# A change to a kernel

A Trainium2 kernel in raw Bass. Each change is traced through the code before it is run; then its result is given, and at the end why.

## The inputs

From the reference program:

~~~python
D_MODEL = 1024
BATCH = 1
SEQ = 512
DEPTH = 1
MIX_WIDTH = D_MODEL
GLA_HEADS = 4
GLA_DV = MIX_WIDTH // 2 // GLA_HEADS
GLA_DK = GLA_DV // 2
GLA_GATE_RANK = 16
GLA_GATE_NORM = 16.0
GLA_CHUNK = 64
SWA_HEAD_DIM = 64
SWA_Q_HEADS = MIX_WIDTH // 2 // SWA_HEAD_DIM
SWA_KV_HEADS = 2
SWA_BLOCK = 128
SWA_WINDOW = 128
REL_BUCKETS = 32
REL_MAX_DIST = 128
D_FF = 4 * D_MODEL
NORM_EPS = 1e-6
COL_SIZES = (
    GLA_HEADS * GLA_DK,
    GLA_HEADS * GLA_DK,
    GLA_HEADS * GLA_DV,
    GLA_HEADS * GLA_DV,
    2 * GLA_GATE_RANK,
    SWA_Q_HEADS * SWA_HEAD_DIM,
    SWA_KV_HEADS * SWA_HEAD_DIM,
    SWA_KV_HEADS * SWA_HEAD_DIM,
)
IN_COLS = int(sum(COL_SIZES))
SPLITS = [int(s) for s in np.cumsum(COL_SIZES)[:-1]]
DEPTH_2 = 2
HEAD_DIM = 64
Q_HEADS = 8
KV_HEADS = 2
GROUP = Q_HEADS // KV_HEADS
ATTN_WIDTH = Q_HEADS * HEAD_DIM
KV_WIDTH = KV_HEADS * HEAD_DIM
WINDOW = 128
BLOCK = 128
POOL_WIDTH = D_MODEL - ATTN_WIDTH
POOL_WINDOWS = (2, 4, 8, 16)
CONV_K = 31
def setup_inputs(seed=0):
    out = dict(first_inputs(seed))
    for name, value in second_inputs(seed + 1).items():
        if name != "x":
            out[name + "_2"] = value
    return out
def setup_inputs(seed=0):
    import zlib
    import numpy as np
    out = dict(_drawn_inputs(seed))
    spreads = {}
    factors = {'gla_norm': 2.888,
     'swa_sink': 64.0,
     'norm_mix_post': 2.937,
     'norm_mlp_pre': 10.244,
     'norm_mlp_post': 13.203,
     'a_sinks_2': 24.874,
     'c_dw_b_2': 15.511,
     'c_ln_b_2': 48.02,
     'pre_norm_2': 2.671,
     'post_norm_2': 11.351,
     'b_pool_scale_2': 3.141,
     'c_ln_g_2': 18.327}
    for name, (base, spread) in spreads.items():
        noise = np.random.default_rng([zlib.crc32(name.encode()), seed]).standard_normal(out[name].shape)
        drawn = base * np.exp(spread * noise) if base else spread * noise
        out[name] = __import__('jax').numpy.asarray(drawn.astype(out[name].dtype))
    for name, factor in factors.items():
        out[name] = (out[name] * factor).astype(out[name].dtype)
    return out
~~~

## The kernel

This version passes the check below. Parts that the changes do not touch are left out, as marked.

~~~python
import numpy as np
import concourse.bass as bass
from concourse import mybir
from contextlib import ExitStack
F32 = mybir.dt.float32
F32R = mybir.dt.float32r
I32 = mybir.dt.int32
ALU = mybir.AluOpType
ACT = mybir.ActivationFunctionType
AX = mybir.AxisListType
P = 128
TOK = 512
NBLK = TOK // P
D = 1024
KT = D // P
# ... lines 16 to 31 left out
PAIRED = 5
# ... lines 33 to 35 left out
DVE_TAPS = 18
ACT_TAPS = TAPS - DVE_TAPS
ADDS = ACT_TAPS - 1
TURN_TILES, TURN_CHUNKS = 4, 6
GATE_AT = (2, 5)
TURN_WORK = (((0, 0), (9, 1)), ((3, 2), (12, 3)), ((12, 4),), ((9, 5),))
TURN_AB = {0: 0, 1: 1, 3: 2, 4: 3}
# ... lines 43 to 45 left out
C_WIN, C_WOUT, C_UP0, C_DN0, C_UP1, C_DN1 = 0, 10, 14, 22, 30, 38
C_AIN, C_ABOUT, C_CAB, C_COUT, C_END = 46, 55, 59, 71, 75
E_WOUT, E_UP0, E_DN0, E_UP1, E_DN1 = 19, 27, 43, 51, 67
E_AIN, E_ABOUT, E_CAB, E_COUT = 75, 93, 101, 125
# ... lines 50 to 84 left out
class Chain:
    def __init__(self, eng, sem):
        self.eng, self.sem, self.n, self.reg, self.per = eng, sem, 0, None, 0
    def link(self, ins):
        self.n += 1
        ins.then_inc(self.sem, 1)
        self.eng.wait_ge(self.sem, self.n if self.reg is None else self.reg * self.per + self.n)
# ... lines 92 to 96 left out
def block_kernel(nc, a, out):
    ctx = ExitStack()
    with ctx:
# ... lines 100 to 112 left out
        resid = sb("resid", [P, KT, TOK])
        act_hi = sb("act_hi", [P, KT, TOK], F32R)
        act_lo = sb("act_lo", [P, KT, TOK], F32R)
        R = sb("R", [P, TOK])
# ... lines 117 to 133 left out
        o1 = m1("o1", [P, KT, TOK])
# ... lines 135 to 150 left out
        v1_tok = sA("v1_tok", [P, NBLK, P])
# ... lines 152 to 166 left out
        x_tok = at("x_tok", [P, NBLK, D], arena)
        relw = at("relw", [33, 8], arena + 4 * NBLK * D)
        hot = at("hot", [33, 512], arena + 4 * NBLK * D + 32)
        relF = at("relF", [8, 512], arena + 4 * NBLK * D + 32 + 2048)
        vec_rows = at("vec_rows", [V_N, P], arena + 4 * NBLK * D + 32 + 4096)
# ... lines 172 to 179 left out
        o2 = eA("o2", [P, KT, TOK])
# ... lines 181 to 184 left out
        v2_tok = eA("v2_tok", [P, NBLK, P])
# ... lines 186 to 196 left out
        pooled = eA("pooled", [P, 4, TOK])
        ty_e = at("ty_e", [P, 2, TOK], eA.pos[0])
        wcnt = at("wcnt", [P, 4, 16], eA.pos[0] + 4096)
        cA = arena_alloc(arena + 4 * KT * TOK)
        conv = cA("conv", [P, KT, TOK])
        gate = cA("gate", [P, KT, TOK])
        glu = cA("glu", [P, 2, CPAD + TOK])
        ab = cA("ab", [P, 2, TOK])
        taps = cA("taps", [P, KT, TAPS])
        tapw = cA("tapw", [P, TURN_TILES, TAPS + 1])
        prod = cA("prod", [P, 4, TOK])
        pacc = cA("pacc", [P, TOK])
# ... lines 209 to 215 stand in the diff
        psT = ctx.enter_context(nc.psum_tensor("psT", [P, 2, 512], F32))
        ps6 = ctx.enter_context(nc.psum_tensor("ps6", [P, 512], F32))
# ... lines 218 to 224 left out
        evac_done = sem("evac_done")
        x_in = [sem(f"x_in{b}") for b in range(NBLK)]
# ... lines 227 to 242 left out
        resid_done = sem("resid_done")
# ... lines 244 to 248 left out
        r_done = sem("r_done")
        ty_done = sem("ty_done")
# ... lines 251 to 268 left out
        o_done = sem("o_done")
# ... lines 270 to 309 left out
        ob_done = sem("ob_done")
        silu2_done = sem("silu2_done")
        taps_in = sem("taps_in")
        sig_done = sem("sig_done")
# ... lines 314 to 335 left out
        def kst(d, t):
            return o1[:, 2 * t + d, :].rearrange("p (b n) -> p b n", b=NBLK)
        def attention_unit(k, work):
# ... lines 339 to 342 left out
            return steps + work + ([("pv", k - 1)] if 1 <= k <= STEPS else [])
        def half_tiles(c):
            return [("tile", c, j, h) for j in range(2) for h in range(2)]
        def first_steps(c):
            return [("pair", c), ("evacuate", c, 0), ("evacuate", c, 1), ("split", c + 2),
                    ("evacuate", c + 1, 0), ("evacuate", c + 1, 1), ("split", c + 3),
                    ("tile", c + 2, 0), ("tile", c + 2, 1)]
        def mixer1_steps():
            steps = first_steps(0)
            steps += [("keys_values", 0), ("split", 4), ("tile", 3, 1)]
            k = 0
            for c in (4, 5, 6, 7, 8):
                for m, half in enumerate(half_tiles(c)[:2 if c == 8 else 4]):
                    work = [half]
                    if m == 0:
                        work.insert(0, ("split_hi", c + 1))
                    if m == 1:
                        work.insert(0, ("split_lo", c + 1))
                    if c in (6, 7) and m % 2:
                        work.append(("gla_values", 2 * (c - 6) + m // 2))
                    if 4 <= k <= 16:
                        if k >= 7 and k % 3 == 1:
                            work.append(("gla_keys", (k - 7) // 3))
                        if k <= 15:
                            work.append((("gla_gate", "gla_decay", "gla_scaled")[(k - 4) % 3], (k - 4) // 3))
                    steps += attention_unit(k, work)
                    k += 1
            rest = half_tiles(8)[2:] + half_tiles(9)
            steps += [("gla_dS", 0), rest[0], ("split_hi", 10), rest[1], ("split_lo", 10), ("gla_dS", 1), rest[2],
                      ("gla_A", 0), rest[3], ("gla_A", 1), ("gla_out", 0), rest[4],
                      ("gla_A", 2), ("gla_out", 1), ("gla_sum", 0), rest[5],
                      ("gla_A", 3), ("gla_out", 2), ("gla_sum", 1), ("attention_halves", 0),
                      ("gla_out", 3), ("gla_sum", 2)]
            return steps
        def mixer2_steps():
# ... lines 378 to 380 left out
            for c in (49, 50, 51, 52, 53):
                for m, half in enumerate(half_tiles(c)):
                    work = [half]
                    if m == 0:
                        work.insert(0, ("split_hi", c + 1))
                    if m == 1:
# ... lines 387 to 392 stand in the diff
            steps += [("split", 55), ("tile", 54, 0), ("tile", 54, 1), ("pool_out", 0)]
            return steps
        def window(layer, n):
            kbs = [b for b in (range(n - 1, n + 2) if layer == 0 else range(n - 1, n + 1)) if 0 <= b < NBLK]
# ... lines 397 to 399 left out
        QH, KH, KX, VT, VTOK, OO = (qs1, q2), (k1, k2), (k1x, k2x), (v1, v2), (v1_tok, v2_tok), (o1, o2)
# ... lines 401 to 405 left out
        def mixer_tile(c, j):
            if c < C_WOUT:
                e = 2 * c + j if c < 3 else (6 if c == 3 else 2 * c - 1 + j)
                return e, 2 + j if c == 1 else (0 if c == 3 else j)
# ... lines 410 to 417 stand in the diff
                sp.wait_ge(lo_done, c - 1)
            def load(slot, w, n0, rows0=0, width=CW):
                rows = w[rows0:rows0 + D, :].rearrange("(k p) n -> p k n", p=P)
                for kk in (slice(0, KT // 2), slice(KT // 2, KT)):
                    sp.dma_start(raw[:, slot, kk, 0:width], rows[:, kk, bass.ds(n0, width)])\
                      .then_inc(raw_ready[slot], 16)
            def load_plain(w, c0, n, n0=0):
                with sp.Fori(0, n // 2) as i:
                    for s in range(2):
                        wait_slot(i * 2 + (c0 + s))
                        load((c0 + s) % 2, w, i * (2 * CW) + (n0 + s * CW))
            w_in, w_out, w_up, w_down = a["w_in"][0], a["w_out"][0], a["w_up"][0], a["w_down"][0]
# ... lines 430 to 435 stand in the diff
                load_plain(w_up, cu, 8, half * FF // 2)
                with sp.Fori(0, 4) as i:
# ... lines 438 to 446 left out
            with sp.Fori(0, 2) as i:
                for s in range(TURN_CHUNKS):
                    slot = (C_CAB + s) % 2
                    wait_slot(i * TURN_CHUNKS + (C_CAB + s))
                    if s in GATE_AT:
                        load(slot, c_w_in, i * (2 * CW) + (2 * D + CW * GATE_AT.index(s)))
                        continue
                    for g in range(2):
                        sp.dma_start(raw[:, slot, :, g * P:(g + 1) * P],
                                     ab_cols[:, :, bass.ds(i * (TURN_TILES * P) + (g * D + TURN_AB[s] * P), P)])\
                          .then_inc(raw_ready[slot], 16)
            load_plain(a["c_w_out_2"][0], C_COUT, 4)
            for f in range(2 * NBLK):
                sp.wait_ge(fo_done[f % 2], f // 2 + 1)
                sp.dma_start(out[0, (f // 2) * P:(f // 2 + 1) * P, (f % 2) * 512:(f % 2 + 1) * 512],
                             o_tok[:, f, :]).then_inc(out_done, 16)
            sp.wait_ge(out_done, 16 * 2 * NBLK)
        @block.tensor
        def _(pe):
# ... lines 466 to 469 left out
            def w_tiles(slot, k, j):
                return w_hi[:, slot, k, j * P:(j + 1) * P], w_lo[:, slot, k, j * P:(j + 1) * P]
            def project(dst, slot, j):
                for k in range(KT):
                    last = mm3(dst, *w_tiles(slot, k, j), act_hi[:, k, :], act_lo[:, k, :], k == 0, k == KT - 1)
                last.then_inc(tile_done[j], 1)
            def project_pair(c, e, n, order=range(KT), between={}):
                if e:
                    pe.wait_ge(evac_done, e)
                order = list(order)
                def part(i, k, s):
                    if i == 0:
                        pe.wait_ge(lo_done, c + s + 1)
                    if s == 0 or i >= PAIRED:
                        pe.wait_ge(act_lo_done, 8 * n + i + 1)
                    for j in range(2):
                        last = mm3(acc[:, 2 * s + j, :], *w_tiles((c + s) % 2, k, j),
                                   act_hi[:, k, :], act_lo[:, k, :], i == 0, i == KT - 1)
                        if i == KT - 1:
                            last.then_inc(tile_done[j], 1)
                for i in range(PAIRED):
                    if i in between:
                        between[i]()
# ... lines 493 to 498 stand in the diff
                for s in range(2):
                    pe.wait_ge(lo_done, c + (s + 1))
                    for j in range(2):
                        pe.wait_ge(evac_done, e + (2 * s + j - 3))
                        for i, k in enumerate(order):
# ... lines 504 to 507 left out
            for b in range(NBLK):
                pe.wait_ge(x_in[b], 16)
                for g in range(2):
                    m = 2 * b + g
                    if m >= 4:
                        pe.wait_ge(resid_done, m - 3)
                    for k in range(4):
                        last = pe.transpose(acc[:, m % 4, k * P:(k + 1) * P],
                                            x_tok[:, b, (4 * g + k) * P:(4 * g + k + 1) * P], ident[:, :])
# ... lines 517 to 523 left out
            def token_sums(n):
                pe.wait_ge(sqsum_done, 7 * (n + 1))
                pe.matmul(ps7[:, :], ones[:, :], sq_sum[:, :], start=True, stop=False)
                pe.wait_ge(sq_done, 8 * (n + 1))
                pe.matmul(ps7[:, :], ones[:, :], sq[:, 1, :], start=False, stop=True).then_inc(rsum_done, 1)
            last_in_bank = {}
            def mixer_tile_pe(c, j, half=None):
# ... lines 531 to 540 left out
                if bank in last_in_bank:
                    pe.wait_ge(evac_done, last_in_bank[bank] + 1)
# ... lines 543 to 553 left out
            def gla_sum(h):
                pe.wait_ge(ogsq_done, h + 1)
                if h >= 2:
                    pe.wait_ge(rr_done, h - 1)
                elif h == 0:
                    pe.wait_ge(kst_done, 4)
                else:
                    pe.wait_ge(o_done, 4)
                pe.matmul((ps6, ps7)[h % 2][:, :], ones[:, :], sq[:, h % 2, :], start=True, stop=True)\
                  .then_inc(ogsum_done, 1)
# ... lines 564 to 569 left out
            def ps7_free(layer, at):
# ... lines 571 to 573 left out
                if turns:
                    pe.wait_ge(o_done, turns)
# ... lines 576 to 579 left out
            def mixer_step_pe(layer, step, at):
                what, i = step[0], step[1]
                if what == "tile":
                    mixer_tile_pe(*step[1:])
# ... lines 584 to 591 stand in the diff
                        pe.wait_ge(bias1_in, 2 * 16)
                        for h in range(8):
                            if h >= 2:
# ... lines 595 to 597 left out
                    pe.wait_ge(evac_done, 6 if layer == 0 else E_AIN + 6)
                    pe.wait_ge(r_done, 1 if layer == 0 else 5)
                    for b in range(NBLK):
# ... lines 601 to 649 left out
                elif what == "gla_values":
                    pe.wait_ge(evac_done, mixer_tile(6 + i // 2, i % 2)[0] + 1)
                    ps7_free(layer, at)
                    for b in range(NBLK):
                        last = pe.transpose(ps7[:, b * P:(b + 1) * P], vaf[:, i % 2, b * P:(b + 1) * P], ident[:, :])
                    last.then_inc(vaT_done, 1)
                elif what == "gla_gate":
                    d, t = i % 2, i // 2
                    if i == 0:
                        pe.wait_ge(mix1_in, 16 * MIX1_LOADS)
                        pe.wait_ge(evac_done, 7)
# ... lines 661 to 663 left out
                elif what == "gla_keys":
                    pe.wait_ge(ks_done, i + 1)
                    ps6_free(layer, at)
                    for b in range(NBLK):
# ... lines 668 to 688 left out
                elif what == "gla_A":
# ... lines 690 to 693 left out
                    for d in range(2):
                        if i >= 1:
                            pe.wait_ge(Am_done, 2 * (i - 1) + d + 1)
                        for m in range(NBLK):
# ... lines 698 to 701 left out
                elif what == "gla_out":
# ... lines 703 to 707 left out
                    for m in range(NBLK):
# ... lines 709 to 720 left out
                elif what == "gla_sum":
                    gla_sum(i)
                elif what == "pool_out":
                    pe.wait_ge(mix2_in, 16 * MIX2_LOADS)
                    pe.wait_ge(o_done, 8)
                    pe.wait_ge(vtok_done, 2)
                    for g in range(4):
                        pe.wait_ge(pooled_done, g + 1)
                        dst = (ps6[:, :], ps7[:, :], psT[:, 0, :], psT[:, 1, :])[g]
                        pe.matmul(dst, pw[:, g, :], pooled[:, g, :], start=True, stop=True).then_inc(yb_ps, 1)
            for at, step in enumerate(STEPS_OF[0]):
                mixer_step_pe(0, step, at)
            order = (4, 5, 6, 7, 0, 1, 2, 3)
            c_par = 0
            pe.wait_ge(Am_done, 8)
# ... lines 736 to 745 stand in the diff
                    with pe.Fori(0, 4) as i:
                        project_chunks(i * 2 + C_UP1, i * 4 + E_UP1)
                c0, e0 = (C_DN0, E_DN0) if half == 0 else (C_DN1, E_DN1)
                with pe.Fori(0, 2) as i:
                    for pair in range(2):
                        for kg in range(2):
                            pe.wait_ge(hlo_done, HID * half + 8 * (kg + 1))
                            pe.wait_ge(lo_done, i * 4 + (c0 + 2 * pair + kg + 1))
                            for j in range(2):
                                bank = 2 * pair + j
                                if kg == 0:
                                    pe.wait_ge(evac_done, i * 4 + (e0 + bank - 3))
# ... lines 758 to 761 left out
            token_sums(3)
# ... lines 763 to 765 left out
            project_pair(C_ABOUT, E_ABOUT, 4)
            project_chunks(C_ABOUT + 2, E_ABOUT + 4)
            token_sums(5)
            c_par = C_CAB
            pe.wait_ge(taps_in, 16)
            for k in range(KT):
# ... lines 772 to 779 stand in the diff
                pe.wait_ge(conv_step, k + 2)
                last = pe.matmul(ps6[:, :], ones[:, :], conv[:, k, :], start=k == 0, stop=k == KT - 1)
# ... lines 782 to 786 left out
            project_pair(C_COUT, E_COUT, 6)
            project_chunks(C_COUT + 2, E_COUT + 4)
            token_sums(8)
            for f in range(2 * NBLK):
                b, half = f // 2, f % 2
                pe.wait_ge(resid_done, 5 * KT if b else 4 * KT + 4 * (half + 1))
                if f >= 4:
                    pe.wait_ge(fo_done[f % 2], f // 2 - 1)
                for k in range(4):
                    last = pe.transpose(acc[:, f % 4, k * P:(k + 1) * P],
                                        resid[:, 4 * half + k, b * P:(b + 1) * P], ident[:, :])
                last.then_inc(fT_done, 1)
        @block.gpsimd
        def _(pool):
            chain = Chain(pool, pool_step)
            pool.memset(eps[:, :], EPS).then_inc(eps_set, 1)
            pool.wait_ge(eps_set, 1)
            chain.link(pool.memset(relw[32:33, :], -1e30))
# ... lines 805 to 824 left out
            def mixer_step_pool(layer, step):
# ... lines 826 to 833 left out
                elif what == "gla_scaled":
                    d, t = i % 2, i // 2
                    pool.wait_ge(evac_done, 11)
                    pool.wait_ge(eb_done, i + 1)
                    if d == 0:
                        pool.wait_ge(enb_done, i + 1)
                        pool.tensor_tensor(kint(d, t), ka[:, t, :], gx[:, :], ALU.mult).then_inc(kint_done, 1)
                    pool.wait_ge(ek_done, i + 1)
                    pool.tensor_tensor(bb[:, :], ka[:, t, :], gl[:, :], ALU.mult).then_inc(ks_done, 1)
                    if d == 1:
                        pool.wait_ge(ks_done, i + 1)
                        pool.tensor_tensor(kint(d, t), ka[:, t, :], gx[:, :], ALU.mult).then_inc(kint_done, 1)
# ... lines 846 to 849 left out
                elif what == "pool_window":
                    pool.wait_ge(evac_done, E_AIN + 2 * (5 + i // 2) + i % 2 + 1)
# ... lines 852 to 857 left out
                    for m in range(i + 1):
                        sh, lo = 1 << m, (2 << m) - 1
                        dst = wsum[:, m % 2, :]
                        chain.link(pool.tensor_tensor(dst[:, lo:], src[:, lo:], src[:, lo - sh:UPAD + TOK - sh], ALU.add))
                        src = dst
                    pool.tensor_tensor(src[:, UPAD:UPAD + 16], src[:, UPAD:UPAD + 16], wcnt[:, i, :], ALU.mult)\
# ... lines 864 to 876 left out
            with pool.Fori(0, 2) as i:
                def gated(t):
                    pool.wait_ge(sig_done, i * TURN_TILES + (t + 1))
                    pool.wait_ge(conv_step, i * TURN_TILES + (max(t - 1, 0) + 1))
                    pool.tensor_tensor(glu[:, t % 2, CPAD:], ab[:, 0, :], ab[:, 1, :], ALU.mult).then_inc(glu_done, 1)
                for t in range(TURN_TILES):
                    work = [(x * ADDS // DVE_TAPS + 1, TURN_AB[s]) for x, s in TURN_WORK[t] if s in TURN_AB]
                    for m in range(1, ACT_TAPS):
                        for x, tile in work:
# ... lines 886 to 893 left out
                        else:
                            pool.wait_ge(pacc_step, i * (TURN_TILES * ADDS) + (ADDS * (t + 1) + m - 1))
# ... lines 896 to 901 stand in the diff
            def exp_ln_tables():
                nc.scalar.preload_act_table_set("natural_log_exp_and_others")
            exp_ln_tables()
# ... lines 905 to 908 left out
            def split(c):
                slot = (c if isinstance(c, int) else c_par) % 2
                if isinstance(c, int):
                    act.wait_ge(raw_ready[slot], 32 * (c // 2 + 1))
                    if c >= 2:
                        act.wait_ge(tile_done[1], c - 1)
                else:
                    act.wait_ge(raw_ready[slot], c * 16 + 16 * (2 - slot))
                    act.wait_ge(tile_done[1], c - 1)
                if isinstance(c, int) and c == 3:
                    act.activation(w_hi[:, slot, :, 0:P], raw[:, slot, :, 0:P], ACT.Copy).then_inc(hi_done, 1)
                else:
                    act.activation(w_hi[:, slot, :, :], raw[:, slot, :, :], ACT.Copy).then_inc(hi_done, 1)
# ... lines 922 to 927 left out
            def token_scale(n, src=None):
                act.wait_ge(rsum_done, n + 1)
                chain.link(act.activation(R[:, :], ps7[:, :], ACT.Ln, bias=eps[:, 0:1], scale=1.0 / D))
                act.activation(R[:, :], R[:, :], ACT.Exp, scale=-0.5).then_inc(r_done, 1)
# ... lines 932 to 939 stand in the diff
            def halves(tensor, order, wait):
                for k in order:
                    wait(act, k)
                    act.activation(act_hi[:, k, :], tensor[:, k, :], ACT.Copy).then_inc(act_hi_done, 1)
            def mixer_step_act(layer, step):
                what, i = step[0], step[1]
                k = 16 * layer + i
                if what in ("split", "split_hi"):
                    split(i)
                elif what == "keys_values":
# ... lines 950 to 952 left out
                    act.wait_ge(evac_done, 6 if layer == 0 else E_AIN + 6)
# ... lines 954 to 956 left out
                    act.activation(VTOK[layer][:, :, :], ps7[:, :].rearrange("p (b n) -> p b n", b=NBLK), ACT.Copy)\
# ... lines 958 to 971 left out
                elif what == "turn":
                    o0 = o_tile(layer, 0)
                    act.wait_ge(oT_done, 4 * layer + i + 1)
                    act.activation(OO[layer][:, o0:o0 + 4, i * P:(i + 1) * P],
                                   ps7[:, :].rearrange("p (h n) -> p h n", h=4), ACT.Copy).then_inc(o_done, 1)
                elif what == "gla_values":
                    act.wait_ge(vaT_done, i + 1)
                    act.activation(va_tok[:, :, i * P:(i + 1) * P], ps7[:, :].rearrange("p (b n) -> p b n", b=NBLK),
                                   ACT.Copy).then_inc(vatok_done, 1)
                elif what == "gla_gate":
# ... lines 982 to 985 left out
                    chain.link(act.activation(gl[:, :], gx[:, :], ACT.Abs))
                    chain.link(act.activation(gl[:, :], gl[:, :], ACT.Exp, scale=-1.0))
# ... lines 988 to 997 left out
                elif what == "gla_keys":
                    act.wait_ge(kT_done, i + 1)
                    act.activation(kst(i % 2, i // 2), ps6[:, :].rearrange("p (b n) -> p b n", b=NBLK), ACT.Copy)\
                       .then_inc(kst_done, 1)
                elif what == "gla_out":
                    act.wait_ge(og_done, i + 1)
                    act.activation(o1[:, i, :], psT[:, i % 2, :], ACT.Copy).then_inc(og_out, 1)
                    act.wait_ge(og_out, i + 1)
                    if i >= 2:
                        act.wait_ge(ogsum_done, i - 1)
                    act.activation(sq[:, i % 2, :], o1[:, i, :], ACT.Square).then_inc(ogsq_done, 1)
# ... lines 1009 to 1028 stand in the diff
                if h >= 2:
# ... lines 1030 to 1035 stand in the diff
            boundary(0, V_PRE1)
            act.wait_ge(relf_ps, 1)
            act.activation(relF[:, :], ps6[0:8, :], ACT.Copy).then_inc(relf_sb, 1)
# ... lines 1039 to 1057 left out
            exp_ln_tables()
            halves(o1, (0, 1, 2, 3), lambda e, k: e.wait_ge(og_gated, k + 1))
            c_par = 0
            def plain_turns(c0, turns, last=True):
                nonlocal c_par
                c_par = c0 + 1
                with act.Fori(0, turns) as i:
                    for s in range(2):
                        c_par = c0 + s + 1
                        split(i * 2 + (c0 + s + 1))
            def squares_of_y(n, e, k0=0):
                for k in range(KT):
                    act.wait_ge(evac_done, e + k + 1)
                    square(n, k, y[:, k, :])
            def out_squares(n, c, e):
                for k in range(KT):
                    if k in (0, 2, 4) and c + 2 + k // 2 < C_END:
                        split(c + 2 + k // 2)
                    act.wait_ge(evac_done, e + k + 1)
                    square(n, k, y[:, k, :])
                if c + 5 < C_END:
                    split(c + 5)
            out_squares(1, C_WOUT, E_WOUT)
# ... lines 1081 to 1083 left out
            for half in range(2):
                cu, cd = (C_UP0, C_DN0) if half == 0 else (C_UP1, C_DN1)
                peeled = half == 0
                m0 = HID * half
                e_off = (E_UP0 if half == 0 else E_UP1 - HID)
                def up_tile(h_slot, idx, hid_ap, static_idx):
                    act.wait_ge(evac_done, idx + (e_off + 1))
# ... lines 1091 to 1097 left out
                if half == 0:
                    for s in range(2):
                        if s == 0:
                            split(cu + 2)
# ... lines 1102 to 1106 left out
                with act.Fori(0, 4 - first) as i:
                    for s in range(2):
                        c_par = cu + s + 1
                        split(i * 2 + (cu + 2 * first + s + 1))
# ... lines 1111 to 1115 left out
                else:
                    for p in range(4):
                        split(cd + 2 * p + 1)
                        split(cd + 2 * p + 2)
                        for j in range(2):
                            act.wait_ge(evac_done, E_DN1 + 2 * p + j + 1)
                            square(3, 2 * p + j, y[:, 2 * p + j, :])
                    split(C_AIN + 1)
# ... lines 1124 to 1141 left out
            with act.Fori(0, 2) as i:
                for t in range(TURN_TILES):
# ... lines 1144 to 1153 stand in the diff
                            act.wait_ge(glu_done, i * TURN_TILES + (t + 2))
                            act.wait_ge(tapw_done, i * 2 + 2)
# ... lines 1156 to 1161 left out
            act.wait_ge(evac_done, E_COUT)
            act.activation(gate[:, :, :], gate[:, :, :], ACT.Silu).then_inc(gsilu_done, 1)
            exp_ln_tables()
# ... lines 1165 to 1170 left out
            for k in range(KT):
# ... lines 1172 to 1174 left out
                if k >= 1:
                    act.wait_ge(yc_done, k)
# ... lines 1177 to 1182 stand in the diff
                act.wait_ge(fT_done, f + 1)
                act.activation(o_tok[:, f, :], acc[:, f % 4, :], ACT.Copy).then_inc(fo_done[0], 1)
        @block.vector
        def _(dve):
            chain = Chain(dve, dve_step)
            c_par = 0
            def split(c):
                slot = (c if isinstance(c, int) else c_par) % 2
                cols = slice(0, P) if isinstance(c, int) and c == 3 else slice(0, CW)
                dve.wait_ge(hi_done, c + 1)
                dve.tensor_tensor(w_lo[:, slot, :, cols], raw[:, slot, :, cols],
                                  w_hi[:, slot, :, cols].bitcast(F32), ALU.subtract).then_inc(lo_done, 1)
            def evac_scaled(c, j, bank, dst, rows=P):
                dve.wait_ge(tile_done[j], c + 1)
                dve.tensor_tensor(dst, acc[0:rows, bank, :], R[0:rows, :], ALU.mult).then_inc(evac_done, 1)
            def lo_of_scaled(n, k, gain):
                dve.wait_ge(act_hi_done, 8 * (0, 2, 3, 5)[n] + k + 1)
                dve.scalar_tensor_tensor(out=act_lo[:, k, :], in0=resid[:, k, :],
                                         scalar=vec[:, gain + k:gain + k + 1],
                                         in1=act_hi[:, k, :].bitcast(F32), op0=ALU.mult, op1=ALU.subtract)\
                   .then_inc(act_lo_done, 1)
            def boundary(n, post, gain, tmp):
# ... lines 1205 to 1212 stand in the diff
                        lo_of_scaled(n, k - 1, gain)
                if gain is not None:
                    lo_of_scaled(n, KT - 1, gain)
            def lower_halves(tensor, order, n, first):
                for m, k in enumerate(order):
                    dve.wait_ge(act_hi_done, 8 * n + first + m + 1)
                    dve.tensor_tensor(act_lo[:, k, :], tensor[:, k, :], act_hi[:, k, :].bitcast(F32), ALU.subtract)\
                       .then_inc(act_lo_done, 1)
            def mixer_tile_dve(c, j):
                e, bank = mixer_tile(c, j)
                if c == 0 and j == 0:
                    dve.wait_ge(r_done, 1)
                if c == C_AIN and j == 0:
                    dve.wait_ge(r_done, 5)
# ... lines 1227 to 1257 left out
            def mixer_step_dve(layer, step):
                what, i = step[0], step[1]
                k = 16 * layer + i
                if what in ("split", "split_lo"):
                    split(i)
# ... lines 1263 to 1265 left out
                elif what == "softmax":
# ... lines 1267 to 1277 left out
                    dve.scalar_tensor_tensor(out=lg[:, :, 1:1 + w], in0=acc[:, 2:4, 0:w], scalar=QSCALE,
                                             in1=BIAS[layer][:, 2 * hp:2 * hp + 2, b0:b0 + w],
                                             op0=ALU.mult, op1=ALU.add).then_inc(logits_done, 1)
# ... lines 1281 to 1283 left out
                    dve.tensor_scalar(sm[:, :, 1], sm[:, :, 0], -1.0, None, ALU.mult).then_inc(negmax_done, 1)
                elif what == "pv":
# ... lines 1286 to 1291 left out
                    dve.tensor_tensor(OQ[layer][:, i % 4, :].rearrange("p (j d) -> p j d", j=2),
                                      ps6[:, 0:P].rearrange("p (j d) -> p j d", j=2),
                                      sm[:, :, 3:4].to_broadcast([P, 2, 64]), ALU.mult).then_inc(oq_done, 1)
# ... lines 1295 to 1301 left out
                elif what == "gla_decay":
# ... lines 1303 to 1305 left out
                    chain.link(dve.scalar_tensor_tensor(out=gx[:, :], in0=gx[:, :], scalar=0.0, in1=gl[:, :],
# ... lines 1307 to 1311 left out
                    dve.tensor_tensor_scan(bb[:, rev], restart[:, :], gx[:, rev], 0.0, ALU.mult, ALU.add)\
# ... lines 1313 to 1319 left out
                elif what == "gla_scaled":
# ... lines 1321 to 1327 left out
                    dve.scalar_tensor_tensor(out=qdec(d, t), in0=qa[:, t, :], scalar=QSCALE, in1=eb[:, :],
                                             op0=ALU.mult, op1=ALU.mult).then_inc(qdec_done, 1)
                elif what == "gla_dS":
# ... lines 1331 to 1333 left out
                    for m in range(NCH - 1):
                        for d in range(2):
# ... lines 1336 to 1340 left out
                            else:
                                dve.wait_ge(S_done, count - 1)
                                ins = dve.scalar_tensor_tensor(out=S[:, i, d, to, :], in0=S[:, i, d, n, :],
                                                               scalar=decay[:, d, i, n:n + 1], in1=src,
                                                               op0=ALU.mult, op1=ALU.add)
                            ins.then_inc(S_done, 1)
                            count += 1
                elif what == "gla_A":
                    for d in range(2):
# ... lines 1350 to 1354 left out
                        mask = masks[:, d:d + 1, :].bitcast(I32).to_broadcast([P, NBLK, P])
                        dve.copy_predicated(Am[:, i % 2, d, :].rearrange("p (m c) -> p m c", c=P), mask,
                                            acc[:, 2 + d, :].rearrange("p (m c) -> p m c", c=P)).then_inc(Am_done, 1)
# ... lines 1358 to 1366 stand in the diff
                       .then_inc(pooled_done, 1)
                elif what == "attention_gate":
                    for h in range(4):
                        dve.wait_ge(silu2_done, h + 1)
                        if h == 0:
# ... lines 1372 to 1379 stand in the diff
                        src = (ps6[:, :], ps7[:, :], psT[:, 0, :], psT[:, 1, :])[g]
                        dve.scalar_tensor_tensor(out=o2[:, 4 + g, :], in0=src, scalar=vec[:, V_PSC + g:V_PSC + g + 1],
                                                 in1=gb2[:, g, :], op0=ALU.mult, op1=ALU.mult).then_inc(ob_done, 1)
                        if g >= 1:
                            lower_halves(o2, (3 + g,), 4, 3 + g)
                    lower_halves(o2, (7,), 4, 7)
            def gla_normed(h):
                dve.wait_ge(rr_done, h + 1)
                dve.tensor_tensor(o1[:, h, :], o1[:, h, :], (bb, eb)[h % 2][:, :], ALU.mult).then_inc(on_done, 1)
            def out_tiles(c, e):
                for k in range(KT):
                    if k in (0, 2, 4) and c + 2 + k // 2 < C_END:
                        split(c + 2 + k // 2)
                    dve.wait_ge(tile_done[k % 2], c + k // 2 + 1)
# ... lines 1394 to 1399 stand in the diff
                dve.tensor_copy(resid[:, 4 * g:4 * g + 4, b * P:(b + 1) * P],
                                acc[:, m % 4, :].rearrange("p (k n) -> p k n", k=4)).then_inc(resid_done, 1)
            dve.wait_ge(vec_done, 1)
# ... lines 1403 to 1410 stand in the diff
            gla_normed(2)
            gla_normed(3)
            for h in range(4):
# ... lines 1414 to 1416 left out
                dve.scalar_tensor_tensor(out=o1[:, h, :], in0=o1[:, h, :], scalar=vec[:, V_GN:V_GN + 1],
                                         in1=ga[:, h, :], op0=ALU.mult, op1=ALU.mult).then_inc(og_gated, 1)
                if h >= 1:
                    lower_halves(o1, (h - 1,), 1, 4 + h - 1)
            lower_halves(o1, (3,), 1, 7)
            out_tiles(C_WOUT, E_WOUT)
            boundary(1, V_POST1, V_PREM, ty)
            dve.wait_ge(r_done, 3)
            def up_tile(j, bank, c, e, m, hid_ap, ring_free):
# ... lines 1426 to 1428 left out
                dve.scalar_tensor_tensor(out=zt[:, j, :], in0=acc[:, bank, :], scalar=0.0, in1=R[:, :],
                                         op0=ALU.max, op1=ALU.mult).then_inc(evac_done, 1)
            for half in range(2):
                cu, cd = (C_UP0, C_DN0) if half == 0 else (C_UP1, C_DN1)
                eu, ed = (E_UP0, E_DN0) if half == 0 else (E_UP1, E_DN1)
                first = 1 if half == 0 else 0
                if half == 0:
                    split(cu + 2)
# ... lines 1437 to 1441 left out
                with dve.Fori(0, 4 - first) as i:
                    for s in range(2):
                        c_par = cu + s + 1
                        split(i * 2 + (cu + 2 * first + s + 1))
# ... lines 1446 to 1453 left out
                with dve.Fori(0, 2) as i:
                    for pair in range(2):
                        for kg in range(2):
                            c_par = cd + kg + 1
                            split(i * 4 + (cd + 2 * pair + kg + 1))
                        for j in range(2):
# ... lines 1460 to 1463 left out
                            if half == 0:
                                dve.tensor_scalar(yt, bank, 1.0, None, ALU.mult).then_inc(evac_done, 1)
                            else:
                                dve.tensor_tensor(yt, bank, yt, ALU.add).then_inc(evac_done, 1)
            split(C_AIN + 1)
# ... lines 1469 to 1472 left out
            boundary(3, V_POST2A, V_PRE2B, ty_c)
            dve.wait_ge(r_done, 7)
# ... lines 1475 to 1477 left out
            with dve.Fori(0, 2) as i:
                def chunk_out(s):
                    c = C_CAB + s
                    for j in range(2):
                        dve.wait_ge(tile_done[j], i * TURN_CHUNKS + (c + 1))
                        bank = acc[:, (2 * s + j) % 4:(2 * s + j) % 4 + 1, :]
                        R3 = R[:, :].rearrange("p (a n) -> p a n", a=1)
                        if s in TURN_AB:
                            if j == 0:
                                dve.wait_ge(glu_done, i * TURN_TILES + (TURN_AB[s] + 1))
                            dst = ab[:, j:j + 1, :]
                        else:
                            dst = gate[:, bass.ds(i * 4 + (2 * GATE_AT.index(s) + j), 1), :]
                        dve.tensor_tensor(dst, bank, R3, ALU.mult).then_inc(evac_done, 1)
# ... lines 1492 to 1496 left out
                for t in range(TURN_TILES):
                    vsteps = DVE_TAPS + 1
                    for m in range(DVE_TAPS):
# ... lines 1500 to 1506 stand in the diff
                            dve.wait_ge(tapw_done, i * 2 + 2)
                            dve.wait_ge(glu_done, i * TURN_TILES + (t + 2))
# ... lines 1509 to 1512 left out
                        if m == 0:
                            ins = dve.tensor_scalar(sums, src, tapw[:, t, 0:1], tapw[:, t, TAPS:TAPS + 1],
                                                    ALU.mult, ALU.add)
                        elif m == 1:
                            ins = dve.tensor_scalar(sums, src, tapw[:, t, 1:2], None, ALU.mult)
                        else:
                            ins = dve.scalar_tensor_tensor(out=sums, in0=src, scalar=tapw[:, t, m:m + 1], in1=sums,
                                                           op0=ALU.mult, op1=ALU.add)
# ... lines 1521 to 1531 left out
            dve.wait_ge(r_done, 8)
            dve.wait_ge(cen_done, KT)
            for k in range(KT + 2):
                if k < KT:
                    dve.tensor_tensor(conv[:, k, :], conv[:, k, :], R[:, :], ALU.mult).then_inc(cn_done, 1)
                if 1 <= k <= KT:
# ... lines 1538 to 1543 left out
                    dve.tensor_tensor(yc[:, m % 2, :], conv[:, m, :], gate[:, m, :], ALU.mult).then_inc(yc_done, 1)
# ... lines 1545 to 1550 left out
            dve.wait_ge(r_done, 9)
            boundary(4, V_POST2B, None, ty_c)
            for f in range(1, 2 * NBLK, 2):
# ... lines 1554 to 1576 left out
~~~

## The check

Each version is built for the chip and then run in the instruction-level simulator with its race detector on. The run must end, and the outputs must be finite and agree with the reference within bounds. A version can fail by a data race, a semaphore race, a deadlock, NaN or inf, wrong values, a read of memory that it has not written, or a refusal by the build. The simulator fills memory that was never written with NaN and refuses most reads of bytes that still belong to an earlier tile.

## Change 1, to the kernel above

~~~diff
--- before.py
+++ after.py
@@ -209,7 +209,7 @@
         vacc = cA("vacc", [P, 2, TOK])
         mu = cA("mu", [P, TOK])
         yc = cA("yc", [P, 2, TOK])
-        ty_c = cA("ty_c", [P, 2, TOK])
+        ty_c = cA("ty_c", [P, 4, TOK])
         tap_rows = at("tap_rows", [TAPS, D], cA.pos[0])
         o_tok = at("o_tok", [P, 2 * NBLK, 512], arena + 4 * KT * TOK)
         acc = ctx.enter_context(nc.psum_tensor("acc", [P, 4, 512], F32))
@@ -387,6 +387,8 @@
                         work.insert(0, ("split_lo", c + 1))
                     if c in (51, 52) and m % 2:
                         work.append(("pool_window", 2 * (c - 51) + m // 2))
+                    if k in (11, 13, 15, 19):
+                        work.append(("pooled", (11, 13, 15, 19).index(k)))
                     steps += attention_unit(k, work) if k < STEPS + 2 else work
                     k += 1
             steps += [("attention_gate", 0)]
@@ -410,8 +412,6 @@
             return E_AIN + 2 * (c - C_AIN) + j, 2 + j if c == C_AIN + 1 else j
         @block.sync
         def _(sp):
-            for b in range(NBLK):
-                sp.dma_start(x_tok[:, b, :], a["x"][0, b * P:(b + 1) * P, :]).then_inc(x_in[b], 16)
             def wait_slot(c):
                 if isinstance(c, int) and c < 2:
                     return
@@ -430,6 +430,9 @@
             for c, n0 in enumerate((QS, QS + CW, KS, ZA, QA, KA, VA, VA + CW, GA, GA + CW)):
                 wait_slot(c)
                 load(c % 2, w_in, n0, 0, P if n0 == ZA else CW)
+                if c == 0:
+                    for b in range(NBLK):
+                        sp.dma_start(x_tok[:, b, :], a["x"][0, b * P:(b + 1) * P, :]).then_inc(x_in[b], 16)
             load_plain(w_out, C_WOUT, 4)
             for half in range(2):
                 cu, cd = (C_UP0, C_DN0) if half == 0 else (C_UP1, C_DN1)
@@ -493,6 +496,8 @@
                     for s in range(2):
                         part(i, order[i], s)
                 for s in range(2):
+                    if PAIRED + s in between:
+                        between[PAIRED + s]()
                     for i in range(PAIRED, KT):
                         part(i, order[i], s)
             def project_chunks(c, e, order=range(KT)):
@@ -584,8 +589,7 @@
                 elif what == "pair":
                     if layer == 0:
                         pe.wait_ge(resid_done, KT)
-                    project_pair(i, (0, E_AIN)[layer], (0, 3)[layer])
-                    token_sums((0, 4)[layer])
+                    project_pair(i, (0, E_AIN)[layer], (0, 3)[layer], between={PAIRED + 1: lambda: token_sums((0, 4)[layer])})
                     last_in_bank.update({0: (0, E_AIN)[layer], 1: (0, E_AIN)[layer] + 1})
                 elif what == "keys_values":
                     if layer == 0:
@@ -736,10 +740,9 @@
             project_pair(C_WOUT, E_WOUT, 1, order, {1: lambda: gla_sum(3)})
             project_chunks(C_WOUT + 2, E_WOUT + 4, order)
             token_sums(1)
-            project_pair(C_UP0, E_UP0, 2)
+            project_pair(C_UP0, E_UP0, 2, between={PAIRED + 1: lambda: token_sums(2)})
             for half in range(2):
                 if half == 0:
-                    token_sums(2)
                     with pe.Fori(0, 3) as i:
                         project_chunks(i * 2 + (C_UP0 + 2), i * 4 + (E_UP0 + 4))
                 else:
@@ -772,8 +775,7 @@
                 last = pe.transpose(ps6[:, k * TAPS:(k + 1) * TAPS], tap_rows[:, k * P:(k + 1) * P],
                                     ident[0:TAPS, 0:TAPS])
             last.then_inc(taps_ps, 1)
-            project_pair(C_CAB, E_CAB, 5)
-            token_sums(6)
+            project_pair(C_CAB, E_CAB, 5, between={PAIRED + 1: lambda: token_sums(6)})
             with pe.Fori(0, TURN_CHUNKS - 1) as i:
                 project_chunks(i * 2 + (C_CAB + 2), i * 4 + (E_CAB + 4))
             for k in range(KT):
@@ -896,6 +898,11 @@
                             pool.tensor_tensor(pacc[:, :], pacc[:, :], prod[:, g % 4, :], ALU.add)\
                                 .then_inc(pacc_step, 1)
             sum_squares(8)
+            pool.wait_ge(r_done, 9)
+            for k in range(1, KT, 2):
+                if k >= 5:
+                    pool.wait_ge(resid_done, 4 * KT + k - 3)
+                pool.tensor_tensor(ty_c[:, 2 * (k // 2 % 2) + 1, :], y[:, k, :], R[:, :], ALU.mult).then_inc(ty_done, 1)
         @block.scalar
         def _(act):
             chain = Chain(act, act_step)
@@ -932,8 +939,8 @@
             def boundary(n, gain):
                 for k in range(KT):
                     act.wait_ge(resid_done, 8 * n + k + 1 if n else KT)
-                    if n == 0 and k < 2:
-                        split(k)
+                    if n == 0 and k == 1:
+                        split(1)
                     act.activation(act_hi[:, k, :], resid[:, k, :], ACT.Copy, scale=vec[:, gain + k:gain + k + 1])\
                        .then_inc(act_hi_done, 1)
                     square((0, 2, 4, 6)[n], k, resid[:, k, :])
@@ -1009,20 +1016,23 @@
                 elif what == "gla_sum":
                     head_scale(i)
                 elif what == "attention_halves":
+                    act.wait_ge(evac_done, E_WOUT)
+                    halves(o1, (4, 5), lambda e, k: e.wait_ge(o_done, 4))
                     split(11)
-                    act.wait_ge(evac_done, E_WOUT)
-                    halves(o1, (4, 5, 6, 7), lambda e, k: e.wait_ge(o_done, 4))
+                    halves(o1, (6, 7), lambda e, k: e.wait_ge(o_done, 4))
                 elif what == "attention_gate":
                     act.wait_ge(evac_done, E_AIN + 10)
                     for h in range(4):
                         act.activation(ga2[:, h, :], ga2[:, h, :], ACT.Silu).then_inc(silu2_done, 1)
                 elif what == "pool_out":
                     act.wait_ge(evac_done, E_ABOUT)
+                    halves(o2, (0, 1), lambda e, k: e.wait_ge(ob_done, k + 1))
+                    split(56)
+                    halves(o2, (2, 3), lambda e, k: e.wait_ge(ob_done, k + 1))
                     for h in range(4):
                         act.activation(gb2[:, h, :], gb2[:, h, :], ACT.Silu).then_inc(silu2_done, 1)
                     exp_ln_tables()
-                    split(56)
-                    halves(o2, range(KT), lambda e, k: e.wait_ge(ob_done, k + 1))
+                    halves(o2, (4, 5, 6, 7), lambda e, k: e.wait_ge(ob_done, k + 1))
             def head_scale(h):
                 rr = (bb, eb)[h % 2]
                 act.wait_ge(ogsum_done, h + 1)
@@ -1030,6 +1040,7 @@
                     act.wait_ge(on_done, h - 1)
                 chain.link(act.activation(rr[:, :], (ps6, ps7)[h % 2][:, :], ACT.Ln, bias=eps[:, 0:1], scale=1.0 / P))
                 act.activation(rr[:, :], rr[:, :], ACT.Exp, scale=-0.5).then_inc(rr_done, 1)
+            split(0)
             act.wait_ge(vec_ps, 1)
             act.activation(vec[:, :], ps7[:, 0:V_N], ACT.Copy).then_inc(vec_done, 1)
             act.wait_ge(vec_done, 1)
@@ -1144,10 +1155,10 @@
                     work = [(x * ACT_TAPS // DVE_TAPS, s) for x, s in TURN_WORK[t]]
                     for m in range(ACT_TAPS):
                         for x, s in work:
-                            if m == x:
-                                if s in TURN_AB:
-                                    act.wait_ge(evac_done, i * (2 * TURN_CHUNKS) + (E_CAB + 2 * s + 2))
-                                    act.activation(ab[:, 1, :], ab[:, 1, :], ACT.Sigmoid).then_inc(sig_done, 1)
+                            if m == x and s in TURN_AB:
+                                act.wait_ge(evac_done, i * (2 * TURN_CHUNKS) + (E_CAB + 2 * s + 2))
+                                act.activation(ab[:, 1, :], ab[:, 1, :], ACT.Sigmoid).then_inc(sig_done, 1)
+                            if m == x + 2:
                                 c_par = C_CAB + s + 2
                                 split(i * TURN_CHUNKS + (C_CAB + s + 2))
                         if m == 0:
@@ -1177,6 +1188,7 @@
                     act.activation(act_hi[:, k - 1, :], yc[:, (k - 1) % 2, :], ACT.Copy).then_inc(act_hi_done, 1)
             act.wait_ge(yc_done, KT)
             act.activation(act_hi[:, KT - 1, :], yc[:, (KT - 1) % 2, :], ACT.Copy).then_inc(act_hi_done, 1)
+            exp_ln_tables()
             out_squares(8, C_COUT, E_COUT)
             token_scale(8)
             for f in range(0, 2 * NBLK, 2):
@@ -1205,8 +1217,12 @@
                 for k in range(KT):
                     if k == 0:
                         dve.wait_ge(r_done, 2 * n)
-                    chain.link(dve.tensor_tensor(tmp[:, k % 2, :], y[:, k, :], R[:, :], ALU.mult))
-                    dve.scalar_tensor_tensor(out=resid[:, k, :], in0=tmp[:, k % 2, :],
+                    slot = k % 2 if n < 4 else k % 4
+                    if n == 4 and k % 2:
+                        dve.wait_ge(ty_done, k // 2 + 1)
+                    else:
+                        chain.link(dve.tensor_tensor(tmp[:, slot, :], y[:, k, :], R[:, :], ALU.mult))
+                    dve.scalar_tensor_tensor(out=resid[:, k, :], in0=tmp[:, slot, :],
                                              scalar=vec[:, post + k:post + k + 1], in1=resid[:, k, :],
                                              op0=ALU.mult, op1=ALU.add).then_inc(resid_done, 1)
                     if gain is not None and k >= 1:
@@ -1358,9 +1374,10 @@
                 elif what == "gla_sum" and i >= 1:
                     gla_normed(i - 1)
                 elif what == "attention_halves":
+                    lower_halves(o1, (4, 5), 1, 0)
                     split(11)
-                    lower_halves(o1, (4, 5, 6, 7), 1, 0)
-                elif what == "pool_window":
+                    lower_halves(o1, (6, 7), 1, 2)
+                elif what == "pooled":
                     dve.wait_ge(wsum_done, i + 1)
                     dve.scalar_tensor_tensor(out=pooled[:, i, :], in0=wsum[:, i % 2, UPAD:], scalar=1.0 / POOLW[i],
                                              in1=uu[:, i, UPAD:], op0=ALU.mult, op1=ALU.subtract)\
@@ -1372,8 +1389,9 @@
                             dve.wait_ge(o_done, 8)
                         dve.tensor_tensor(o2[:, h, :], o2[:, h, :], ga2[:, h, :], ALU.mult).then_inc(ob_done, 1)
                 elif what == "pool_out":
+                    lower_halves(o2, (0, 1), 4, 0)
                     split(56)
-                    lower_halves(o2, range(4), 4, 0)
+                    lower_halves(o2, (2, 3), 4, 2)
                     for g in range(4):
                         dve.wait_ge(silu2_done, 5 + g)
                         dve.wait_ge(yb_ps, g + 1)
@@ -1394,6 +1412,7 @@
                     dve.tensor_copy(y[:, k, :], acc[:, k % 4, :]).then_inc(evac_done, 1)
                 if c + 5 < C_END:
                     split(c + 5)
+            split(0)
             for m in range(2 * NBLK):
                 b, g = m // 2, m % 2
                 dve.wait_ge(xT_done, m + 1)
@@ -1403,8 +1422,8 @@
             dve.wait_ge(resid_done, KT)
             for k in range(KT - 1):
                 lo_of_scaled(0, k, V_PRE1)
-                if k < 2:
-                    split(k)
+                if k == 1:
+                    split(1)
             lo_of_scaled(0, KT - 1, V_PRE1)
             for step in STEPS_OF[0]:
                 mixer_step_dve(0, step)
@@ -1500,7 +1519,7 @@
                         for x, s in TURN_WORK[t]:
                             if m == x:
                                 chunk_out(s)
-                            if m == x + 3:
+                            if m == x + 5:
                                 c_par = C_CAB + s + 2
                                 split(i * TURN_CHUNKS + (C_CAB + s + 2))
                         if m == 0:
~~~

### Trace

1. Hunks in order.
 - `ty_c` grows from 2 to 4 slots (+4096 bytes) and moves `tap_rows`.
 - `mixer2_steps` adds `("pooled", i)` at k = 11, 13, 15, 19.
 - The x loads move behind chunk 0's loads.
 - `project_pair` gains `between` keys 5 and 6, and token_sums 0, 4, 2, 6 move to key 6 (bank ps7).
 - Pool gains a tail that writes `ty_c` slots 1 and 3 and increments `ty_done`.
 - ACT and DVE `split(0)` move to the front.
 - `attention_halves` and `pool_out` interleave halves with splits.
 - In the turns, the ACT split moves to x+2 and the DVE split to x+5.
 - One table preload is added, and `boundary` on DVE takes the odd products from Pool.

2. Space and aliasing. `[P, 4, TOK]` is 8192 bytes. `o_tok` starts at arena + 16384 and spans 8·512·4 = 16384 bytes, which is exactly `conv`, so it does not touch `ty_c`. `tap_rows` starts at `cA.pos[0]`, after the larger `ty_c`. The arena total and the lines that guard the `tap_rows` DMA are left out, so no printed line shows an overflow or overlap.

3. Start. Can the x reorder stall anything? For c = 0, `wait_slot(0)` returns, two DMAs give raw_ready[0] = 32, then the four x DMAs go out. ACT `split(0)` waits only for 32 and makes hi_done 1. DVE `split(0)` waits for hi_done 1 and makes lo_done 1. Neither needs x. In ACT's `boundary(0)`, k = 1 runs `split(1)` (hi_done 2) before act_hi k = 1. DVE takes `lo_of_scaled(0, 1)` (act_hi_done 2), then `split(1)` (hi_done 2). Each chunk is split once per engine, in order. No cycle forms.

4. `between` at key 6. Calls: i = 0..4 for both s, then s = 0 with i = 5..7, then key 6, then s = 1 with i = 5..7. Key 5 is absent. Can ps7 or R be overwritten too early? The s = 0 parts wait `act_lo_done, 8 * n + i + 1`, up to 8n+8, so DVE has finished the boundary's reads of R before rsum_done lets ACT rewrite R. The previous ps7 reader is the earlier `token_scale`, whose r_done precedes that boundary. For n = 0 it is the `vec` copy, closed by vec_done before the scaled halves. Can sqsum_done 7(n+1) depend on the s = 1 tiles? The squares come from ACT's boundary loop, which, as far as printed, waits only for resid_done; nothing printed there needs the new pair. The open accumulation in acc sits in other banks than ps7, so `first_mm` there clears none of its bits (the Trainium skill's PSUM page limits the clear to one bank). Closed.

5. Pooled steps. `pool_window` sits at k = 9, 11, 13, 15 for i = 0..3. `pooled` i comes at k = 11, 13, 15, 19, appended directly after window i+1. Window 1 writes `wsum[:, 0]` at m = 0, the slot that pooled 0 reads, so the changed kernel needs a pooled_done wait in the omitted lines 852 to 857. With such a wait, does window 1 on Pool block DVE before pooled 0? Nothing lies between these two entries, and DVE's "pool_window" branch is gone, so DVE reaches pooled 0 needing only wsum_done 1 and earlier steps. Windows 2 and 3 behave alike. Pooled 3 at k = 19 is the last trip (c = 53, m = 3) and precedes pool_out, where PE waits `pooled_done, g + 1`. Order and counts hold.

6. `attention_halves`. ACT waits evac_done 19 (all mixer 1 tiles), so overwriting act_hi is safe. It writes halves 4, 5 (act_hi_done 9, 10), `split(11)` (hi_done 12), then 6, 7 (11, 12). DVE waits 8+0+1 = 9 and 10, splits, then 8+2+1 = 11 and 12. They match.

7. `pool_out`. ob_done 1..4 come from DVE's attention_gate. ACT: halves 0, 1 (act_hi_done 33, 34), `split(56)`, halves 2, 3 (35, 36), four Silu (silu2_done 5..8), then 4..7 behind ob_done 5..8. DVE: 33, 34, split, 35, 36, then g = 0 waits silu2_done 5 and makes ob_done 5. At g = 1 ob_done 6 comes before `lower_halves(o2, (4,), 4, 4)`, which waits 37. ACT supplies that from ob_done 5. The last waits 40. No loop.

8. Turns. ACT_TAPS is 13. DVE x values are 0, 9, 3, 12, 12, 9; +5 gives 5, 14, 8, 17, 17, 14, all below 18. The ACT positions are 0, 6, 2, 8, 8, 6; +2 gives 2, 8, 4, 10, 10, 8, all below 13. No split is dropped. Could s = 3 deadlock? ACT before m = 10 needs products through 9, and the four-slot ring needs Pool to have consumed product 5. Pool's `gated(2)` stands at m = 12·12//18+1 = 9, later, and its sig_done is issued at ACT m = 8. DVE's chunk_out(3) at m = 12 precedes its split at 17. At turn 0, ACT issues its sigmoid at m = 0 before waiting for glu, Pool's `gated(0)` is at m = 1, and the split at ACT m = 2 feeds DVE m = 5. In trip 1, the last split is C_CAB+6+7 = 72, chunk 1 of C_COUT. Closed.

9. Final boundary. Pool waits r_done 9, which also follows the squares of every y tile. Pool slots are 1, 3, 1, 3 for k = 1, 3, 5, 7; DVE `k % 4` gives the same. Before k = 5 Pool waits resid_done 34, meaning k = 0 and 1 are finished; before k = 7 it waits 36, meaning k = 3 is read. DVE waits ty_done 1, 2, 3, 4. Even tiles use slots 0, 2, 0, 2, each linked on DVE. Could ty_done have another increment? It is declared before the change and no printed line uses it; omitted lines cannot be judged. The Pool operands are fp32 SBUF tensors, legal for that engine. Boundary 3 keeps `k % 2`. o_tok writes that start early land in `conv`, away from ty_c.

10. The table preload before `out_squares(8)` changes only which set is active, and Ln and Exp follow it. The riskiest new access is Pool's reuse of `ty_c` slots 1 and 3, closed by `pool.wait_ge(resid_done, 4 * KT + k - 3)` and DVE's `ty_done` wait. No fault follows from the printed lines; what remains open is the arena total and the moved `tap_rows`. The forecast is a pass.

Verdict before the run: it passes the check (chance of passing: 84 in 100).

### Result

The version passed the check.

## Why change 1 passed

A near version deadlocked:

~~~text
DeadlockException: Deadlock detected!
simulate(): machine quiescent with 30 timeline(s) still parked — deadlock:
  core 0 I-1785: parked on SemWait { wait: SyncWait { sync_type: semaphore, id: 129, ant_name: Some("act_lo_done"), wait_mode: sem_ge_imm, wait_value: Some(13), wait_reg: None }, receive_overhead_ns: 29 }
  core 0 I-4359: parked on SemWait { wait: SyncWait { sync_type: semaphore, id: 130, ant_name: Some("sq_done"), wait_mode: sem_ge_imm, wait_value: Some(9), wait_reg: None }, receive_overhead_ns: 8 }
[cut]
~~~

From that version to this one:

~~~diff
--- before.py
+++ after.py
@@ -492,9 +492,11 @@
                             last.then_inc(tile_done[j], 1)
                 for i in range(PAIRED):
+                    if i in between:
+                        between[i]()
                     for s in range(2):
                         part(i, order[i], s)
                 for s in range(2):
-                    if s in between:
-                        between[s]()
+                    if PAIRED + s in between:
+                        between[PAIRED + s]()
                     for i in range(PAIRED, KT):
                         part(i, order[i], s)
@@ -588,5 +590,5 @@
                     if layer == 0:
                         pe.wait_ge(resid_done, KT)
-                    project_pair(i, (0, E_AIN)[layer], (0, 3)[layer], between={1: lambda: token_sums((0, 4)[layer])})
+                    project_pair(i, (0, E_AIN)[layer], (0, 3)[layer], between={PAIRED + 1: lambda: token_sums((0, 4)[layer])})
                     last_in_bank.update({0: (0, E_AIN)[layer], 1: (0, E_AIN)[layer] + 1})
                 elif what == "keys_values":
@@ -736,8 +738,8 @@
             c_par = 0
             pe.wait_ge(Am_done, 8)
-            project_pair(C_WOUT, E_WOUT, 1, order, {0: lambda: gla_sum(3)})
+            project_pair(C_WOUT, E_WOUT, 1, order, {1: lambda: gla_sum(3)})
             project_chunks(C_WOUT + 2, E_WOUT + 4, order)
             token_sums(1)
-            project_pair(C_UP0, E_UP0, 2, between={1: lambda: token_sums(2)})
+            project_pair(C_UP0, E_UP0, 2, between={PAIRED + 1: lambda: token_sums(2)})
             for half in range(2):
                 if half == 0:
@@ -774,5 +776,5 @@
                                     ident[0:TAPS, 0:TAPS])
             last.then_inc(taps_ps, 1)
-            project_pair(C_CAB, E_CAB, 5, between={1: lambda: token_sums(6)})
+            project_pair(C_CAB, E_CAB, 5, between={PAIRED + 1: lambda: token_sums(6)})
             with pe.Fori(0, TURN_CHUNKS - 1) as i:
                 project_chunks(i * 2 + (C_CAB + 2), i * 4 + (E_CAB + 4))
~~~

The order of PE's waits could most easily break at `project_pair(C_WOUT, E_WOUT, 1, order, {1: lambda: gla_sum(3)})`. For n = 1, PE waits `act_lo_done, 8 * n + i + 1`. At i = 0 to 3 that is 9 to 12, supplied by `attention_halves` (tiles 4 to 7 of `o1`). At i = 4 it is 13, for `order[4]` = 0, whose low half comes from `lower_halves(o1, (h - 1,), 1, 4 + h - 1)`. DVE reaches that only after `gla_normed(3)`, which waits rr_done 4. ACT gives it in `head_scale(3)` after ogsum_done 4, which `gla_sum(3)` on PE raises.

The near version called the hook under key 0 after the whole `for i in range(PAIRED)` loop, so PE parked at 13 first: the message's `act_lo_done` wait of 13. The parked `sq_done` wait of 9 is likely downstream.

Here `if i in between: between[i]()` stands inside the loop, so `gla_sum(3)` is issued before part 1. The second hook, `PAIRED + s`, serves only the token sums, whose squares need no tile of the pair. The deciding rule comes from the code: PE's stream may not wait for a value that its own later matmul must cause.

On a chip. No chip run of this version is shown, and a pass in the simulator leaves that open.

The trace in hindsight. The forecast was right. Step 4 came nearest: it ran the key-6 calls and found their squares independent of the second pair. It never ran the `C_WOUT` call, whose hook has key 1 here and key 0 in the near version, which locks there, so the most fragile wait (13, behind `gla_sum(3)`) went unexamined, and step 10 named the `ty_c` reuse instead.

Step 5, "appended directly after window i+1", is false for i = 3: there is no window 4, and window 3 is at k = 15 while pooled 3 is at k = 19. Step 4's "waits only for resid_done" is too narrow: for n = 0 ACT's `boundary` also runs `split(1)`, which waits for raw_ready[1]; that needs no tile of the pair either, so the conclusion stands. Step 5 also rested on a left-out pooled_done wait and a left-out start of k, step 8 on the unprinted wait for the four-slot `prod` ring. The pass settles the arena total and `tap_rows` for build and simulator.

To carry over. When a hook is moved inside a software-ordered PE loop, check every call of the helper, the unchanged ones too, for a semaphore wait ahead of the hook whose increment depends, through other engines, on the hook's own matmul.
